# A change to a kernel

A Trainium2 kernel in raw Bass. Each change is traced through the code before it is run; then its result is given, and at the end why.

## The inputs

From the reference program:

~~~python
D_MODEL = 1024
BATCH = 1
SEQ = 256
DEPTH = 2
N_HEADS = 16
HEAD_DIM = D_MODEL // N_HEADS
Q_CHUNK = 64
NEG_INF = -1e30
LN_EPS = 1e-5
MOBA_BLOCK = 256
MOBA_TOPK = 3
NSA_KV_HEADS = 4
NSA_GROUP = N_HEADS // NSA_KV_HEADS
CMP_LEN = 32
CMP_STRIDE = 16
CMP_HIDDEN = 256
SLC_BLOCK = 64
SLC_TOPN = 16
SLC_LOCAL = 2
WINDOW = 512
REL_BUCKETS = 32
REL_MAX_DIST = 128
N_EXPERTS = 32
N_GROUPS = 8
EXPERTS_PER_GROUP = N_EXPERTS // N_GROUPS
TOP_K = 2
D_EXPERT = 512
MOE_BLOCK = 128
N_MOBA_LAYERS = (DEPTH + 1) // 2
N_NSA_LAYERS = DEPTH // 2
DEEPNORM_ALPHA = (2 * DEPTH) ** 0.25
DEEPNORM_BETA = (8 * DEPTH) ** -0.25
kernel_name = 'moba_nsa_deepnorm_grouped_moe'
_drawn_inputs = setup_inputs
def setup_inputs(seed: int = 0) -> dict:
    key = jax.random.key(seed)
    ks = jax.random.split(key, 20)
    nrm = lambda k, shape, s: jax.random.normal(k, shape, jnp.float32) * s
    HD = N_HEADS * HEAD_DIM
    d_in_nsa = HD + 6 * NSA_KV_HEADS * HEAD_DIM + 3 * N_HEADS
    return dict(
        x=nrm(ks[0], (BATCH, SEQ, D_MODEL), 1.0),
        rel_bias=nrm(ks[1], (REL_BUCKETS, N_HEADS), 0.5),
        router_w=nrm(ks[2], (D_MODEL, N_EXPERTS), D_MODEL ** -0.5),
        router_b=nrm(ks[3], (N_EXPERTS,), 0.01),
        ln_g=1.0 + nrm(ks[4], (DEPTH, 2, D_MODEL), 0.05),
        ln_b=nrm(ks[5], (DEPTH, 2, D_MODEL), 0.05),
        moba_w_in=nrm(ks[6], (N_MOBA_LAYERS, D_MODEL, 3 * HD), D_MODEL ** -0.5),
        moba_w_out=nrm(ks[7], (N_MOBA_LAYERS, HD, D_MODEL), DEEPNORM_BETA * HD ** -0.5),
        nsa_w_in=nrm(ks[8], (N_NSA_LAYERS, D_MODEL, d_in_nsa), D_MODEL ** -0.5),
        nsa_w_out=nrm(ks[9], (N_NSA_LAYERS, HD, D_MODEL), DEEPNORM_BETA * HD ** -0.5),
        nsa_pos_k=nrm(ks[10], (N_NSA_LAYERS, CMP_LEN, HEAD_DIM), 0.1),
        nsa_pos_v=nrm(ks[11], (N_NSA_LAYERS, CMP_LEN, HEAD_DIM), 0.1),
        nsa_ck_w1=nrm(ks[12], (N_NSA_LAYERS, CMP_LEN * HEAD_DIM, CMP_HIDDEN), (CMP_LEN * HEAD_DIM) ** -0.5),
        nsa_ck_w2=nrm(ks[13], (N_NSA_LAYERS, CMP_HIDDEN, HEAD_DIM), CMP_HIDDEN ** -0.5),
        nsa_cv_w1=nrm(ks[14], (N_NSA_LAYERS, CMP_LEN * HEAD_DIM, CMP_HIDDEN), (CMP_LEN * HEAD_DIM) ** -0.5),
        nsa_cv_w2=nrm(ks[15], (N_NSA_LAYERS, CMP_HIDDEN, HEAD_DIM), CMP_HIDDEN ** -0.5),
        moe_w_gate=nrm(ks[16], (DEPTH, N_EXPERTS, D_MODEL, D_EXPERT), D_MODEL ** -0.5),
        moe_w_up=nrm(ks[17], (DEPTH, N_EXPERTS, D_MODEL, D_EXPERT), D_MODEL ** -0.5),
        moe_w_down=nrm(ks[18], (DEPTH, N_EXPERTS, D_EXPERT, D_MODEL), DEEPNORM_BETA * D_EXPERT ** -0.5),
    )
def setup_inputs(seed=0):
    import zlib
    import numpy as np
    out = dict(_drawn_inputs(seed))
    spreads = {}
    factors = {'nsa_pos_k': 25.074, 'nsa_pos_v': 2.732}
    for name, (base, spread) in spreads.items():
        noise = np.random.default_rng([zlib.crc32(name.encode()), seed]).standard_normal(out[name].shape)
        drawn = base * np.exp(spread * noise) if base else spread * noise
        out[name] = __import__('jax').numpy.asarray(drawn.astype(out[name].dtype))
    for name, factor in factors.items():
        out[name] = (out[name] * factor).astype(out[name].dtype)
    return out
~~~

## The kernel

This version passes the check below. Parts that the changes do not touch are left out, as marked.

~~~python
from contextlib import ExitStack
import numpy as np
import concourse.bass as bass
from concourse import mybir
F32 = mybir.dt.float32
I32 = mybir.dt.int32
U32 = mybir.dt.uint32
ALU = mybir.AluOpType
ACT = mybir.ActivationFunctionType
AX = mybir.AxisListType.X
P = 128
D = 1024
SEQ = 256
NT = SEQ // P
KT = D // P
# ... lines 16 to 23 left out
E, EG, NG = 32, 4, 8
# ... lines 25 to 40 left out
def t5_buckets(n):
    exact = BUCKETS // 2
    nf = np.maximum(n, 1).astype(np.float32)
    large = exact + (np.log(nf / np.float32(exact)) / np.float32(np.log(MAX_DIST / exact))
                     * (BUCKETS - exact)).astype(np.int32)
    return np.where(n < exact, n, np.minimum(large, BUCKETS - 1))
def shape_tables():
    p = np.arange(P)
    cols = {}
    cols["ident"] = np.eye(P)
    cols["upto"] = (p[:, None] <= p[None, :]).astype(float)
    cols["ones"] = np.ones((P, P))
    cols["slot2"] = np.tile(np.arange(P), (P, 1))
    e = np.arange(E)
# ... lines 55 to 61 stand in the diff
    cols["unseen"] = np.where(seen, 0.0, NEG).reshape(P, -1)
    dist = np.arange(BIAS_W) - (P - 1)
    hot = np.zeros((P, BIAS_W))
    hot[t5_buckets(np.maximum(dist, 0)), np.arange(BIAS_W)] = dist >= 0
    hot[BUCKETS] = dist < 0
    cols["bucket"] = hot
    at, place = 0, {}
    for name, c in cols.items():
        place[name] = (at, at + c.shape[1])
        at += c.shape[1]
    return np.ascontiguousarray(np.concatenate(list(cols.values()), 1), dtype=np.float32), place
# ... lines 73 to 75 left out
def build(nc, x_in, rel_bias, router_w, router_b, ln_g, ln_b, moba_w_in, moba_w_out, nsa_w_in, nsa_w_out,
# ... lines 77 to 79 left out
    with ctx:
        def sb(name, shape, dt=F32):
            return ctx.enter_context(nc.sbuf_tensor(name, shape, dt))
# ... lines 83 to 86 left out
        ring = sb("ring", [P, NSLOT, SLOT])
        xs = sb("xs", [P, NT, D])
        acc = sb("acc", [P, NT, D])
        norm_w = sb("norm_w", [P, 2, D])
        bias = sb("bias", [P, HEADS, SEQ])
        xT = sb("xT", [P, KT, SEQ])
        work = sb("work", [P, 4 * 2048])
        tab = sb("tab", [P, place["bucket"][0]])
        softmax_area = sb("softmax_area", [P, SLOT])
        probs = softmax_area[:, 0:18 * P].rearrange("p (j k) -> p j k", k=3 * P)
        probsT = softmax_area[:, 18 * P:30 * P].rearrange("p (j k) -> p j k", k=3 * P)
        rel_w = sb("rel_w", [BUCKETS + 1, HEADS])
        router = sb("router", [P, (KT - 1) * E + P])
        router_bias = sb("router_bias", [P, E])
        logit_bias = sb("logit_bias", [P, E])
        norm_cols = sb("norm_cols", [P, 2, LAYERS, KT])
        pos_cols = sb("pos_cols", [P, 2, 16])
        nsa_area = sb("nsa_area", [P, SLOT // 2])
# ... lines 105 to 113 left out
        cmp_max = sb("cmp_max", [P, NT, HEADS])
        cmp_sum = sb("cmp_sum", [P, NT, HEADS])
        job_max = sb("job_max", [P, 3, 2, NT])
        job_sum = sb("job_sum", [P, 3, 2, NT])
        job_scale = sb("job_scale", [P, 3, 2, NT])
        stats = sb("stats", [P, NT, 12])
        moments = sb("moments", [P, NT, 2])
        rstd = sb("rstd", [P, NT])
# ... lines 122 to 127 stand in the diff
        ordered = sb("ordered", [P, NT, 2, E])
        crowd_key = sb("crowd_key", [P, 2, E])
        crowd_sorted = sb("crowd_sorted", [P, E])
        order = sb("order", [P, E], U32)
        expert_cap = sb("expert_cap", [P, E])
        crowded = sb("crowded", [P, 1])
        crowded_i = sb("crowded_i", [P, 1], I32)
        bank = [ctx.enter_context(nc.psum_tensor(f"bank{i}", [P, 512], F32)) for i in range(8)]
# ... lines 136 to 138 left out
        def table(name, n=P):
            a, b = place[name]
            return tab[0:n, a:b]
        ident = table("ident")
# ... lines 143 to 146 left out
        qT = work[:, 0:2048].rearrange("p (m q) -> p m q", q=SEQ)
        kT = work[:, 2048:4096].rearrange("p (m q) -> p m q", q=SEQ)
        v_tok = work[:, 4096:6144].rearrange("p (k n) -> p k n", k=NT)
        oT = work[:, 6144:8192].rearrange("p (m q) -> p m q", q=SEQ)
        HALF_K = KT // 2
        x_sums = [part.rearrange("p (t q) -> p t q", q=P) for part in
                  (acc[:, 0, 512:D], acc[:, 1, 512:D], work[:, 6144:6656], work[:, 6656:7168])]
        v_w_sums = [part.rearrange("p (t n) -> p t n", n=512) for part in
                    (softmax_area[:, 0:2048], softmax_area[:, 2048:4096], nsa_area[:, :])]
        nsa_kT = work[:, 2048:4096].rearrange("p (b k q) -> p b k q", b=2, k=KV)
        nsa_v = work[:, 4096:5120].rearrange("p (b k n) -> p b k n", b=2, k=NT)
        cmp_p = work[:, 5120:6144].rearrange("p (t h n) -> p t h n", t=NT, n=32)
        cmp_sT = work[:, 6144:7168].rearrange("p (b n) -> p b n", b=2)
        cmp_pT = acc[:, 0, :].rearrange("p (g q) -> p g q", g=KV)
        cmp_in = acc[:, :, :].rearrange("p t d -> p (t d)").rearrange("p (b l n) -> p b l n", b=2, l=16)
        xsP = acc[:, :, :].rearrange("p k (t d) -> p k t d", t=KT)
        total = xs
        xgT_wide = work[:, 2048:4096].rearrange("p (t s) -> p t s", s=GSLOTS)
        xgT_narrow = work[:, 2048:3072].rearrange("p (t s) -> p t s", s=P)
        y_slot = work[:, 4096:5120]
        silu = work[:, 5632:6144]
# ... lines 168 to 174 stand in the diff
        pick_wT_1 = work[:, 7808:8064].rearrange("p (t q) -> p t q", t=NT)
        hidT = work[:, 7296:7808].rearrange("p (m s) -> p m s", s=P)
        hidT_narrow = work[:, 7296:7552].rearrange("p (m s) -> p m s", s=2 * CAP_NARROW)
        pick = work[:, 5120:5632].rearrange("p (t s) -> p t s", t=NT)
        ov_xgT = xgT_narrow
        ov_yT = work[:, 0:1024].rearrange("p (t s) -> p t s", s=P)
        ov_pick = pick[:, :, 0:P]
        router_t = router[:, 0:KT * E].rearrange("p (t n) -> p t n", t=KT)
        router_tmp = work[:, 7808:8064].rearrange("p (t n) -> p t n", t=KT)
        router_red = work[:, 8064:8128]
        small = work[:, 6656:6784].rearrange("p (k t g) -> p k t g", t=NT, g=NG)
        def cols(w, c):
# ... lines 187 to 189 left out
        moba_uses = [cols(moba_w_in[0], c) for c in (0, 2, 4, 5, 1, 3)] + [rows(moba_w_out[0], c) for c in (0, 1)]
        cmp_w1 = [w[0].rearrange("(l p) n -> p l n", p=P) for w in (nsa_ck_w1, nsa_cv_w1)]
        nsa_uses = ([cols(nsa_w_in[0], c) for c in (2, 0, 1)] + cmp_w1 + [cols(nsa_w_in[0], c) for c in (3, 4)]
# ... lines 193 to 202 left out
        spare_parts = {SPARE_SLOTS[0]: [work[:, 0:2048], xT[:, :, :].rearrange("p t q -> p (t q)")],
                       SPARE_SLOTS[1]: [nsa_area[:, :], norm_w[:, :, :].rearrange("p w d -> p (w d)")]}
        split_parts = [work[:, 3072:4096], xs[:, :, :].rearrange("p t d -> p (t d)"), slot_views[BIAS_SLOT][:, 3 * D:4 * D]]
# ... lines 206 to 305 left out
        logits_ready, logits_shifted, logits_exp = sem("logits_ready"), sem("logits_shifted"), sem("logits_exp")
# ... lines 307 to 401 left out
        def _(sp):
            def ring_free(u):
                key = use_before[ring_order[u]]
                if key:
                    sp.wait_ge(*freed(key))
            def load_fixed(l, n, src):
# ... lines 408 to 410 left out
                sp.dma_start(dst, src).then_inc(loaded[slot_no(u)], 16)
# ... lines 412 to 418 left out
            def load_use(l, i, j, experts):
                kind, e = PAIR_USES[j]
                u = ring_use["pair", l, i, j]
                if i == PAIRS - 1 and kind == "down":
                    ring_free(u)
                    dst, src = slot_for(kind, slot_no(u)), weights_of(l, kind, experts[e])
                    sp.dma_start(dst[:, 0:FT // 2, :], src[:, 0:FT // 2, :]).then_inc(last_half, 16)
                    seconds.append((u, dst, src))
                    if e == 1:
                        for u, dst, src in seconds:
                            sp.dma_start(dst[:, FT // 2:FT, :], src[:, FT // 2:FT, :]).then_inc(loaded[slot_no(u)], 16)
# ... lines 430 to 434 left out
                if before == ("pair", l, 1, 5):
                    (shared, shared_dst, shared_src), = shared_quarter
                    sp.wait_ge(down_done[l], downs_through(1))
                    sp.dma_start(shared_dst[:, 6:KT, :], shared_src[:, 6:KT, :]).then_inc(loaded[slot_no(shared)], 16)
                    shared_quarter.clear()
                cuts = refill_cuts(before)
                if len(cuts) > 2:
                    _, _, i_before, j_before = before
                    in_parts.append((u, dst, src))
                    if j_before % 2:
                        for n in range(1, len(cuts)):
                            for u, dst, src in in_parts:
                                if ring_order[u][2:] == (1, 5) and n == 1:
                                    continue
                                if n + 1 < len(cuts):
                                    sp.wait_ge(part_done, 7 * l + parts_done(i_before, j_before, n))
# ... lines 451 to 457 left out
                                sp.dma_start(part, src[:, x:y, :]).then_inc(loaded[slot_no(u)], 16)
# ... lines 459 to 461 left out
                sp.dma_start(dst, src).then_inc(loaded[slot_no(u)], 16)
            def load_spare(l, j, half):
# ... lines 464 to 466 left out
                sp.dma_start(spare_parts[s][half].rearrange("p (t n) -> p t n", t=KT // 2),
                             weights_of(l, kind, 2 + e)[:, at, :]).then_inc(loaded[s], 16)
            def load_bias_slot(l, a, b, part):
                u = ring_use["pair", l, 0, 4]
                sp.dma_start(part.rearrange("p (t n) -> p t n", t=b - a), weights_of(l, "down", 0)[:, a:b, :]).then_inc(loaded[slot_no(u)], 16)
            def load_split(l, n):
                part = split_parts[n]
                a, b = ((0, 1), (1, FT - 1), (FT - 1, FT))[n]
                sp.dma_start(part.rearrange("p (t n) -> p t n", t=b - a), weights_of(l, "down", 2)[:, a:b, :]).then_inc(loaded[SPLIT_SLOT], 16)
            def load_first_quarter(l):
                u = ring_use["pair", l, 1, 5]
                sp.wait_ge(part_done, 7 * l + 1)
                sp.dma_start(slot_for("down", slot_no(u))[:, 0:1, :], weights_of(l, "down", 3)[:, 0:1, :]).then_inc(loaded[slot_no(u)], 16)
            def load_experts(l):
                for j in range(4):
                    load_use(l, 0, j, (0, 1))
                sp.wait_ge(scores_read[l], len(job_pairs[l]))
                load_bias_slot(l, 0, FT - 1, slot_views[BIAS_SLOT][:, 0:3 * D])
                load_spare(l, 2, 0)
                load_split(l, 0)
                load_split(l, 2)
                load_use(l, 0, 5, (0, 1))
                load_bias_slot(l, FT - 1, FT, y_slot)
                load_spare(l, 3, 0)
                for j in range(2):
# ... lines 492 to 498 stand in the diff
                load_first_quarter(l)
                load_use(l, 1, 5, (2, 3))
                sp.wait_ge(order_ready, 4 * (l + 1))
                for i in range(FIXED // 2, PAIRS):
                    n = sorted_at(i)
                    experts = [sp.value_load(order[0:1, n + e:n + e + 1], min_val=0, max_val=E - 1) for e in range(2)]
                    for j in range(USES_PER_PAIR):
                        load_use(l, i, j, experts)
            for tt in range(NT):
                sp.dma_start(xs[:, tt, :], x_in[0, tt * P:(tt + 1) * P, :]).then_inc(x_loaded[tt], 16)
            for l, uses in enumerate((moba_uses, nsa_uses)):
                for n, src in enumerate(uses):
                    if l and n == 6:
                        sp.wait_ge(dist_stored, 16)
                        sp.wait_ge(*freed(bias_before))
                        sp.dma_start(bias[:, :, :], dist_windows()).then_inc(bias_reloaded, 16)
# ... lines 515 to 517 left out
                    for k, (a, b) in enumerate(FIRST_PARTS):
                        sp.dma_start(ring[:, 0, :].rearrange("p (t n) -> p t n", t=KT)[:, a:b, :], src[:, a:b, :]).then_inc(first_loaded[k], 16)
                load_experts(l)
                sp.wait_ge(flag_ready, l + 1)
                flag = sp.value_load(crowded_i[0:1, 0:1], min_val=0, max_val=1)
                with sp.If(flag > 0):
                    for j in range(USES_PER_PAIR):
                        sp.wait_ge(*pair_freed(l, j, PAIRS - 1))
                    with sp.Fori(0, E) as e:
                        sp.wait_ge(ov_pe[l], e * OV_PE + 1)
                        for s, kind in enumerate(("gate", "up", "down")):
                            sp.dma_start(slot_for(kind, s), weights_of(l, kind, e)).then_inc(ov_loaded[l], 16)
                    sp.wait_ge(ov_pe[l], E * OV_PE + 1)
                with sp.Else():
                    sp.nop()
            for tt in range(NT):
                for k, part in enumerate(last_parts(1, tt)):
                    sp.wait_ge(normed_tiles, norm_tiles(1, 1, tt) + k)
                    sp.dma_start(out[0, tt * P:(tt + 1) * P, part], xs[:, tt, part]).then_inc(stored, 16)
            sp.wait_ge(stored, 16 * (NT + 1))
        @block.gpsimd
        def _(pool):
# ... lines 540 to 542 left out
            nc.gpsimd.memset(router[:, KT * E:], 0.0).then_inc(pads_ready, 1)
            pool.wait_ge(first_loaded[1], 16)
            pool.dma_start(router[:, 0:KT * E].rearrange("p (t n) -> p t n", t=KT),
# ... lines 546 to 572 left out
            def scale_probs(l):
                for s in range(len(job_pairs[l])):
                    pool.wait_ge(scale_ready[l], s + 1)
                    pr = probs[:, 2 * (s % 3) + 1, 0:P]
                    nc.gpsimd.tensor_scalar(pr, pr, job_scale[:, s % 3, 1, 0:1], None, ALU.mult).then_inc(probs_pool[l], 1)
# ... lines 578 to 580 left out
                    n = sorted_at(at // 2) + at % 2
                    e = pool.value_load(order[0:1, n:n + 1], min_val=0, max_val=E - 1)
                    nc.gpsimd.tensor_copy(ordered[:, :, :, at:at + 1],
                                          assigned[:, :, :, bass.ds(e, 1)]).then_inc(ordered_ready, 1)
            load_norm(0)
            for l in range(LAYERS):
                if l:
                    nc.gpsimd.memset(cmp_in[:, :, :, KV * N_CMP:], 0.0).then_inc(pads_ready, 1)
                scale_probs(l)
# ... lines 590 to 596 stand in the diff
        @block.tensor
        def _(pe):
            mm, tr = nc.tensor.matmul, nc.tensor.transpose
            def arrived(l, n):
                u = ring_use["fixed", l, n, 0]
                pe.wait_ge(loaded[slot_no(u)], loads_through(u))
            def transpose_x(n, tt, of=xs):
                after(pe, xT_copied, 2 * (NT * n + tt))
# ... lines 605 to 615 left out
            def project_T(l, g, w, lhs_cols):
                proj_bank_free(l, g)
                for n, pick_cols in enumerate(lhs_cols):
                    for t in range(KT):
                        last = mm(bank[g % 2][:, n * SEQ:(n + 1) * SEQ], pick_cols(w, t), xT[:, t, :],
                                  start=(t == 0), stop=(t == KT - 1))
                return last
            def project_tok(l, g, w, tt, width=512):
                proj_bank_free(l, g)
                for t in range(KT):
                    last = mm(bank[g % 2][:, 0:width], xT[:, t, tt * P:(tt + 1) * P], w[:, t, 0:width],
# ... lines 627 to 630 left out
            def attention(l, job, project, compressed=None, transpose_cmp=None):
                n_steps = len(job_pairs[l])
                for s in range(n_steps + 3):
                    if s < n_steps:
# ... lines 635 to 639 left out
                        for a in range(2):
                            mm(bank[2 + a][:, 0:P], both[a]["q"][:, 0:P], both[a]["k"][:, 0:P], start=True, stop=True)
                        for a in range(2):
                            last = mm(bank[2 + a][:, P:3 * P], both[a]["q"][:, P:SEQ], both[a]["k"], start=True, stop=True)
# ... lines 644 to 666 left out
                    if 0 <= s - 3:
# ... lines 668 to 683 left out
                        for a in range(2):
                            mm(ps[a][:, 0:SEQ], both[a]["v"](0), pt[a][:, 0:SEQ], start=br == 0 and not compressed, stop=False)
                        for a in range(2):
                            last = mm(ps[a][:, P:SEQ], both[a]["v"](1), pt[a][:, SEQ:3 * P], start=False, stop=final)
# ... lines 688 to 690 left out
            def out_product(l, m, tt, n):
                return mm(bank[2 * tt + n][:, :], oT[:, m, tt * P:(tt + 1) * P], out_weights(l, m)[:, n * 512:(n + 1) * 512],
# ... lines 693 to 718 left out
            def sum_router(l, b):
                pe.wait_ge(router_sums, l + 1)
                mm(bank[b][:, 0:2 * E], table("ones"), router_red, start=True, stop=True).then_inc(router_psum, 1)
            def spread_row(l, r):
                if r == 0:
                    pe.wait_ge(rows_loaded, 32 * (l + 1))
                at = slice(32 * r, 32 * r + 1)
                mm(bank[2][:, :], table("ones")[at, :], norm_rows[at, :], start=True, stop=True).then_inc(row_psum, 1)
                pe.wait_ge(row_copied, len(ROW_PAIRS) * l + r + 1)
            def keep_warm(n, width=512):
                for _ in range(n):
                    mm(bank[2][:, 0:width], ident, tab[:, 0:width], start=True, stop=True)
            def route_tokens(l):
                def logits(tt, a, b):
                    for t in range(a, b):
                        last = mm(bank[6][:, tt * P:(tt + 1) * P], xT[:, t, tt * P:(tt + 1) * P], router[:, t * E:t * E + P],
                                  start=(t == 0), stop=(t == KT - 1))
                    return last
                pe.wait_ge(router_ready, l + 1)
                pe.wait_ge(small_loaded, SMALL_LOADS)
                pe.wait_ge(pads_ready, 2)
                xT_here(2 * l + 1, 0)
# ... lines 741 to 750 stand in the diff
                mm(bank[7][:, E:2 * E], table("ones"), chosen[:, 0, :], start=False, stop=True).then_inc(ranks_ready, 1)
                mm(bank[4][:, 0:E], table("ones"), chosen[:, 0, :], start=True, stop=False)
                mm(bank[4][:, 0:E], table("ones"), chosen[:, 1, :], start=False, stop=True).then_inc(ranks_ready, 1)
            SPREAD_BANKS = [4, 0, 1, 7]
            def acc_to_psum(l):
                pe.wait_ge(acc_added[l], 4 * (PAIRS - 1))
                pe.wait_ge(pickwT_ready[l], PAIRS)
                for k, b in enumerate(LAST_BANKS):
                    tt, n = divmod(k, 2)
                    mm(bank[b][:, :], ident, total[:, tt, n * 512:(n + 1) * 512], start=True, stop=False)
            def gather(l, g, part, halves=(0, 1)):
                if part == 0 and 0 in halves:
                    if g == 0:
                        keep_warm(1, 256)
# ... lines 765 to 767 left out
                for half in halves:
# ... lines 769 to 778 left out
                    for n in range(2):
                        t = 4 * part + 2 * half + n
                        for tt in range(NT):
                            last = mm(bank[b][:, n * slots:(n + 1) * slots], xsP[:, tt, t, :], pick[:, tt, 0:slots],
# ... lines 783 to 798 left out
            def gate_up(l, i):
                at, cap = slots_of(i)
                for k, done, free in ((0, gate_done, silu_ready), (1, up_done, hid_ready)):
# ... lines 802 to 811 left out
                    for t in range(KT):
                        if k == 0 and t in (0, 2, 4, 6):
                            pe.wait_ge(xg_act[l] if t in (2, 6) else xg_dve[l], 2 * group_of[i] + 1 + t // 4)
                        for part in range(parts):
                            for e in range(2):
                                row = 64 * part + cap * e
                                last = mm(bank[2 + k][row:row + cap, 0:width], xgT_of(group_of[i])[:, t, at + e * cap:at + (e + 1) * cap],
# ... lines 819 to 822 left out
            def transpose_hidden(l, i):
# ... lines 824 to 828 left out
                else:
                    for m in range(FT):
                        for half in range(2):
                            at = slice(64 * half, 64 * half + 64)
                            last = mm(bank[4][at, m * 64:(m + 1) * 64], hid[at, m:FF // 2:FT], ident[at, at], start=True, stop=True)
# ... lines 834 to 841 left out
            def down(l, i):
# ... lines 843 to 849 left out
                if i < 2:
                    for m in range(FT):
                        for n in range(2):
                            for e in range(2):
                                last = mm(bank[5 + n][e * CAP_WIDE:(e + 1) * CAP_WIDE, :], hidT[:, m, e * CAP_WIDE:(e + 1) * CAP_WIDE],
# ... lines 855 to 860 left out
                if i in WIDE_PAIRS:
                    for n in range(2):
                        for m in range(FT):
                            for e in range(2):
                                last = mm(bank[5 + n][e * CAP_WIDE:(e + 1) * CAP_WIDE, :], hidT[:, m, e * CAP_WIDE:(e + 1) * CAP_WIDE],
# ... lines 866 to 868 left out
                for m in range(FT):
                    if i == PAIRS - 1 and m == FT // 2:
                        keep_warm(LAYERS - l)
                        w = [weights(l, i, 4 + e) for e in range(2)]
                    for n in range(2):
                        for e in range(2):
                            row = 64 * n + CAP_NARROW * e
                            last = mm(bank[5][row:row + CAP_NARROW, :],
# ... lines 877 to 879 left out
            def spread(l, i):
# ... lines 881 to 885 left out
                for k, b in enumerate(SPREAD_BANKS if i < PAIRS - 1 else LAST_BANKS):
                    tt, n = divmod(k, 2)
                    if i in WIDE_PAIRS:
                        mm(bank[b][:, :], picksT(i)[:, tt, :], y_slot[:, n * 512:(n + 1) * 512], start=True, stop=True).then_inc(spread_ready[l], 1)
                    else:
                        rows_n = slice(64 * n, 64 * (n + 1))
                        mm(bank[b][:, :], pick_wT[rows_n, tt, :], y_slot[rows_n, 0:512],
                           start=i < PAIRS - 1, stop=True).then_inc(spread_ready[l], 1)
            def experts(l):
# ... lines 895 to 933 left out
                if l + 1 < LAYERS:
                    keep_warm(4)
# ... lines 936 to 1045 left out
            mm(bank[6][0:HEADS, 0:BIAS_W], rel_w[:, :], bucket_rows, start=True, stop=True).then_inc(dist_ready, 1)
# ... lines 1047 to 1097 left out
            def first_tiles(tt, g):
                w = nsa_slot(slot8, 0)
                for n in range(2):
                    for t in range(KT):
                        last = mm(bank[g][:, n * SEQ + tt * P:n * SEQ + (tt + 1) * P], tile_cols(2 * g + n)(w, t),
                                  xT[:, t, tt * P:(tt + 1) * P], start=(t == 0), stop=(t == KT - 1))
# ... lines 1104 to 1125 left out
            for lp in range(16):
                for b in range(2):
                    last = mm(bank[2][CMP_ROWS * b:CMP_ROWS * (b + 1), 0:CMP_HID], cmp_in[:, b, lp, :], nsa_slot(slot16, 3 + b)[:, lp, :],
# ... lines 1129 to 1137 left out
            for f in range(2):
                for hp in (0, DH):
                    mm(bank[4][hp:hp + DH, 0:P], cmp_w2[:, 0, f, :], cmp_hidT[:, f, :], start=(f == 0), stop=(f == 1))
            for hkv in range(KV):
                at = CMP_ROWS + hkv * N_CMP
                for f in range(2):
                    for g in range(GROUP):
                        last = mm(bank[5][32 * g:32 * g + N_CMP, hkv * DH:(hkv + 1) * DH],
# ... lines 1146 to 1151 left out
            for hkv in range(KV):
                for g in range(GROUP):
                    half = slice(DH * (g % 2), DH * (g % 2) + DH)
                    last = mm(bank[2 + hkv // 2][32 * g:32 * g + 32, hkv % 2 * SEQ:(hkv % 2 + 1) * SEQ],
# ... lines 1156 to 1181 left out
            def compressed(h, ps):
                hkv, g = divmod(h, GROUP)
                at = slice(32 * g, 32 * g + N_CMP)
                return mm(ps, cmp_val[at, hkv, :], cmp_pT[at, hkv, :], start=True, stop=False)
# ... lines 1186 to 1191 left out
        def _(dve):
            v = nc.vector
            links = [0]
            def link(ins):
                links[0] += 1
                ins.then_inc(dve_chain, 1)
                dve.wait_ge(dve_chain, links[0])
            def softmax_steps(l, scale):
                n_steps = len(job_pairs[l])
                def scale_job(j):
                    dve.wait_ge(exp_ready[l], j + 1)
                    ins = v.reciprocal(job_scale[:, j % 3, :, :], job_sum[:, j % 3, :, :])
                    if scale:
                        link(ins)
                        ins = v.tensor_tensor(job_scale[:, j % 3, :, :], job_scale[:, j % 3, :, :], scale(*job_pairs[l][j]), ALU.mult)
                    ins.then_inc(scale_ready[l], 1)
                    dve.wait_ge(scale_ready[l], j + 1)
                    for a, tt, x, y in ((0, 0, 0, P), (0, 1, P, 3 * P), (1, 1, P, 3 * P)):
                        pr = probs[:, 2 * (j % 3) + a, x:y]
                        last = v.tensor_scalar(pr, pr, job_scale[:, j % 3, a, tt:tt + 1], None, ALU.mult)
                    last.then_inc(probs_dve[l], 1)
                for s in range(n_steps + 4):
# ... lines 1214 to 1217 left out
                    if s < n_steps:
# ... lines 1219 to 1221 left out
                        for a in range(2):
                            for tt, (x, y) in enumerate(((0, P), (P, 3 * P))):
                                last = v.tensor_tensor_reduce(
                                    out=probs[:, 2 * (s % 3) + a, x:y], in0=bank[2 + a][:, x:y], in1=bias_for(2 * m + a, tt),
                                    scale=1.0, scalar=-3e38, op0=ALU.add, op1=ALU.max, accum_out=job_max[:, s % 3, a, tt:tt + 1])
                        last.then_inc(scores_read[l], 1)
                        dve.wait_ge(scores_read[l], s + 1)
                        v.tensor_scalar(job_max[:, s % 3, :, :], job_max[:, s % 3, :, :], -1.0, None, ALU.mult).then_inc(max_ready[l], 1)
# ... lines 1230 to 1246 left out
            def add_piece(l, tt, n):
                dve.wait_ge(mix_ready, 4 * l + (1 if tt == 0 else 3 + n))
                part = slice(n * 512, (n + 1) * 512)
                v.scalar_tensor_tensor(acc[:, tt, part], xs[:, tt, part], ALPHA, bank[2 * tt + n][:, :], ALU.mult, ALU.add).then_inc(mix_added, 1)
            def count_half(tt, n):
                return v.bn_stats(stats[:, tt, 6 * n:6 * n + 6], acc[:, tt, n * 512:(n + 1) * 512])
            def variance(tt):
                link(v.bn_aggr(moments[:, tt, :], stats[:, tt, :]))
                v.tensor_scalar(rstd[:, tt:tt + 1], moments[:, tt, 1:2], EPS, None, ALU.add).then_inc(var_ready, 1)
            def fold_router(l):
                def cols_of(w):
                    return norm_cols[:, w, l, :].unsqueeze(2).to_broadcast([P, KT, E])
# ... lines 1259 to 1261 left out
                link(v.tensor_tensor(router_tmp, router_t, cols_of(1), ALU.mult))
                link(v.tensor_reduce(router_red[:, E:2 * E], over_t(router_tmp), AX, ALU.add))
                link(v.tensor_tensor(router_t, router_t, cols_of(0), ALU.mult))
                v.tensor_reduce(router_red[:, 0:E], over_t(router_t), AX, ALU.add).then_inc(router_sums, 1)
            def centre_router(l, b):
                dve.wait_ge(router_psum, l + 1)
                v.tensor_tensor(logit_bias[:, :], router_bias[:, :], bank[b][:, E:2 * E], ALU.add)
                v.scalar_tensor_tensor(router_t, bank[b][:, 0:E].unsqueeze(1).to_broadcast([P, KT, E]), -1.0 / D, router_t,
                                       ALU.mult, ALU.add).then_inc(router_ready, 1)
            def norm_tile(l, n, tt):
                k = norm_tiles(l, n, tt)
                dve.wait_ge(norm_loaded, 32 * (l + 1))
                v.scalar_tensor_tensor(xs[:, tt, :], acc[:, tt, :], moments[:, tt, 0:1], norm_w[:, 0, :], ALU.subtract, ALU.mult)
                dve.wait_ge(std_ready, k)
                link(v.reciprocal(rstd[:, tt:tt + 1], rstd[:, tt:tt + 1]))
                v.scalar_tensor_tensor(xs[:, tt, :], xs[:, tt, :], rstd[:, tt:tt + 1], norm_w[:, 1, :], ALU.mult, ALU.add).then_inc(normed_tiles, 1)
            def attention_norm(l):
                for tt in range(NT):
                    for n in range(2):
                        add_piece(l, tt, n)
                        dve.wait_ge(mix_added, 4 * l + 2 * tt + n + 1)
                        last = count_half(tt, n)
                    link(last)
                    variance(tt)
                    norm_tile(l, 0, tt)
            def route_tokens(l):
# ... lines 1288 to 1295 stand in the diff
                link(v.tensor_reduce(one[:, 0, :], pr, AX, ALU.max))
# ... lines 1297 to 1337 stand in the diff
                v.tensor_tensor(pick[:, :, 0:slots_in(g)].rearrange("p t (e s) -> p t e s", s=cap),
                                table("slot2")[:, 1:1 + cap].unsqueeze(1).unsqueeze(1).to_broadcast([P, NT, 2 * n, cap]),
                                slots[:, :, 2 * first:2 * (first + n)].unsqueeze(3).to_broadcast([P, NT, 2 * n, cap]),
                                ALU.is_equal).then_inc(pick_ready[l], 1)
            def crowding(l):
                counts = bank[4][:, 0:E]
                dve.wait_ge(ranks_ready, 2 * l + 2)
                key, rest = crowd_key[:, 0, :], crowd_key[:, 1, :]
                link(v.tensor_tensor(key, counts, table("count_unit"), ALU.mult))
                link(v.tensor_tensor(key, key, table("expert"), ALU.add))
                for r in range(4):
# ... lines 1349 to 1351 left out
                    if r < 3:
                        link(v.match_replace(rest, eight, key if r == 0 else rest, -1.0))
                fewest = crowd_sorted[:, 2 * len(WIDE_PAIRS) - FIXED - 1:2 * len(WIDE_PAIRS) - FIXED]
                link(v.tensor_scalar(expert_cap[:, :], key, fewest, float(CAP_WIDE - CAP_NARROW), ALU.is_ge, ALU.mult))
                link(v.tensor_tensor(expert_cap[:, :], expert_cap[:, :], table("least_cap"), ALU.add))
                link(v.tensor_tensor(rest, counts, expert_cap[:, :], ALU.subtract))
                link(v.tensor_reduce(crowded[:, :], rest, AX, ALU.max))
                link(v.tensor_scalar(crowded[:, :], crowded[:, :], 0.0, None, ALU.is_gt))
                v.tensor_copy(crowded_i[:, :], crowded[:, :]).then_inc(flag_ready, 1)
            def experts(l):
                def hidden(i):
# ... lines 1363 to 1365 left out
                    v.tensor_tensor(hid[:, 0:n], silu[:, 0:n], bank[3][:, 0:n], ALU.mult).then_inc(hid_ready[l], 1)
                def add(i):
                    after(dve, acc_added[l], 4 * i)
                    for k, b in enumerate((4, 0, 1, 7)):
# ... lines 1370 to 1372 left out
                        if i == 0:
                            token = xsP[:, tt, :, n * 64:(n + 1) * 64].rearrange("p t d -> p d t")
                            v.scalar_tensor_tensor(c.rearrange("p (d t) -> p d t", t=KT), token, ALPHA,
                                                   bank[b][:, :].rearrange("p (d t) -> p d t", t=KT), ALU.mult, ALU.add).then_inc(acc_added[l], 1)
                            continue
                        v.tensor_tensor(c, c, bank[b][:, :], ALU.add).then_inc(acc_added[l], 1)
# ... lines 1379 to 1386 left out
                def weigh(i):
                    at, cap = slots_of(i)
                    ws = weight if i < FIXED // 2 else ordered[:, :, 1, :]
# ... lines 1390 to 1393 left out
                    for again in range(1 if i in WIDE_PAIRS else 2):
                        last = v.tensor_tensor(pick_w[:, :, 64 * again:64 * again + 2 * cap].rearrange("p t (e s) -> p t e s", s=cap),
                                               pick[:, :, at:at + 2 * cap].rearrange("p t (e s) -> p t e s", s=cap),
                                               ws[:, :, 2 * i:2 * i + 2].unsqueeze(3).to_broadcast([P, NT, 2, cap]), ALU.mult)
# ... lines 1398 to 1408 left out
                for i in range(PAIRS):
# ... lines 1410 to 1417 left out
                    if i == PAIRS - 1:
                        add(i - 1)
                    if i == 2:
                        add(0)
# ... lines 1422 to 1429 left out
                    if i < PAIRS - 1:
                        add(i - 1)
# ... lines 1432 to 1442 left out
            def overflow(l):
                with dve.If(flag[l] > 0):
# ... lines 1445 to 1449 left out
                    with dve.Fori(0, E) as e:
                        for r in range(2):
# ... lines 1452 to 1455 left out
                            v.scalar_tensor_tensor(route[:, 6, :, :], slot_of, -float(P * r + 1), expert_cap[:, :].unsqueeze(1).to_broadcast([P, NT, E]),
                                                   ALU.add, ALU.subtract).then_inc(ov_dve[l], 1)
                            dve.wait_ge(ov_dve[l], n + 1)
                            v.tensor_tensor(ov_pick, table("slot2").unsqueeze(1).to_broadcast([P, NT, P]),
                                            route[:, 6, :, bass.ds(e, 1)].to_broadcast([P, NT, P]), ALU.is_equal).then_inc(ov_chain[l], 1)
                            dve.wait_ge(ov_chain[l], e * 2 + r + 1)
                            v.tensor_tensor(pick_w, ov_pick, weight[:, :, bass.ds(e, 1)].to_broadcast([P, NT, P]),
                                            ALU.mult).then_inc(ov_dve[l], 1)
# ... lines 1464 to 1467 left out
                            v.tensor_tensor(hid, silu, bank[3][:, :], ALU.mult).then_inc(ov_dve[l], 1)
# ... lines 1469 to 1472 left out
                            for tt in range(NT):
                                for c in range(2):
                                    a = total[:, tt, c * 512:(c + 1) * 512]
                                    last = v.tensor_tensor(a, a, bank[6 * (1 - tt) + c][:, :], ALU.add)
# ... lines 1477 to 1486 left out
            def expert_norm(l):
                for tt in range(NT):
# ... lines 1489 to 1494 left out
                    else:
                        dve.wait_ge(act_stats, ACT_STATS * (l + 1))
                        v.scalar_tensor_tensor(rstd[:, 1:2], squares[:, 0:1], EPS, squares[:, 1:2], ALU.add, ALU.add).then_inc(var_ready, 1)
                    k = norm_tiles(l, 1, tt)
                    dve.wait_ge(row_copied, len(ROW_PAIRS) * (l + 1))
                    for n in range(2):
                        part = slice(n * 512, (n + 1) * 512)
                        v.scalar_tensor_tensor(acc[:, tt, part], bank[LAST_BANKS[2 * tt + n]][:, :],
                                               neg_mean[:, 2:3] if tt else moments[:, tt, 0:1],
                                               norm_w[:, 0, part], ALU.add if tt else ALU.subtract, ALU.mult)
                    dve.wait_ge(std_ready, k)
                    link(v.reciprocal(rstd[:, tt:tt + 1], rstd[:, tt:tt + 1]))
# ... lines 1507 to 1512 stand in the diff
                              bank[FIRST_BANKS[tt] + 1][:, :].rearrange("p (t q) -> p t q", q=P)).then_inc(xT_copied, 1)
            def moba_copy(g):
                hh, kind = divmod(g // 2, 2)
                dve.wait_ge(proj_ready[0], g + 1)
                if kind == 0:
                    ins = v.tensor_scalar(qT[:, 4 * hh:4 * hh + 2, :].rearrange("p m q -> p (m q)"), bank[0][:, :], DH ** -0.5, None, ALU.mult)
                else:
                    ins = v.tensor_copy(kT[:, 4 * hh:4 * hh + 2, :].rearrange("p m q -> p (m q)"), bank[0][:, :])
# ... lines 1521 to 1524 left out
            def add_x_blocks():
                dve.wait_ge(xT_copied, 2 * NT)
                x11, x12, x21, x22 = [xT[:, HALF_K * k:HALF_K * (k + 1), tt * P:(tt + 1) * P] for tt in range(NT) for k in range(2)]
                v.tensor_tensor(x_sums[2], x11, x21, ALU.subtract)
                link(v.tensor_tensor(x_sums[0], x21, x22, ALU.add))
# ... lines 1530 to 1543 left out
            def add_values():
                def add(out, value, b, values_added):
                    after(dve, v_added, values_added)
                    v.tensor_tensor(out, value, bank[b][:, :], ALU.add).then_inc(v_added, 1)
# ... lines 1548 to 1550 left out
                add(c22, c11, 5, 0)
                add(c11, c11, 1, 0)
                add(c21, c22, 4, 1)
                dve.wait_ge(v_psum, 3)
                add(c12, c22, 0, 1)
                dve.wait_ge(v_psum, 4)
                add(c21, c21, 1, 3)
                add(c22, c12, 1, 4)
                dve.wait_ge(v_psum, 5)
                add(c12, c12, 5, 4)
# ... lines 1561 to 1572 left out
            def nsa_copy(g):
# ... lines 1574 to 1576 left out
                elif g < 7:
                    c = g // 2 - 2
                    ins = v.tensor_scalar(qT[:, 4 * c + 2:4 * c + 4, :].rearrange("p m q -> p (m q)"), bank[0][:, :], DH ** -0.5, None, ALU.mult)
# ... lines 1580 to 1584 left out
            link(v.tensor_scalar(gates[:, :, :], gates[:, :, :], 1.0, None, ALU.add))
# ... lines 1586 to 1591 left out
            for b in range(2):
                last = v.tensor_tensor(cin[:, b, :, :], cin[:, b, :, :], pos_cols[:, b, :].unsqueeze(2).to_broadcast([P, 16, KV * N_CMP]), ALU.add)
# ... lines 1594 to 1608 left out
            for tt in range(NT):
                unseen = table("unseen")[:, 16 * tt:16 * tt + N_CMP].unsqueeze(1).to_broadcast([P, HEADS, N_CMP])
                link(v.tensor_tensor(cp[:, tt, :, :], bank[6 + tt][:, :].rearrange("p (h n) -> p h n", n=32)[:, :, 0:N_CMP], unseen, ALU.add))
            link(v.tensor_reduce(cmp_max[:, :, :], cp, AX, ALU.max))
            v.tensor_tensor(cp, cp, cmp_max[:, :, :].unsqueeze(3).to_broadcast([P, NT, HEADS, N_CMP]), ALU.subtract).then_inc(cs_centred, 1)
            dve.wait_ge(cs_exp, 1)
            link(v.tensor_reduce(cmp_sum[:, :, :], cp, AX, ALU.add))
            link(v.reciprocal(cmp_sum[:, :, :], cmp_sum[:, :, :]))
            gate3 = gates[:, :, :].rearrange("p t (h b) -> p t h b", b=3)
            link(v.tensor_tensor(cmp_sum[:, :, :], cmp_sum[:, :, :], gate3[:, :, :, 0], ALU.mult))
            for tt in range(NT):
                seen_tt = table("seen")[:, 16 * tt:16 * tt + N_CMP].unsqueeze(1).to_broadcast([P, HEADS, N_CMP])
                link(v.tensor_tensor(cp[:, tt, :, :], cp[:, tt, :, :], seen_tt, ALU.mult))
            v.tensor_tensor(cp, cp, cmp_sum[:, :, :].unsqueeze(3).to_broadcast([P, NT, HEADS, N_CMP]), ALU.mult).then_inc(cp_ready, 1)
# ... lines 1623 to 1630 left out
        def _(act):
            s_ = nc.scalar
            act.dma_start(tab[:, 0:P], tables[:, 0:P]).then_inc(ident_loaded, 16)
            def xT_copy(n, tt):
                for half in range(2):
                    act.wait_ge(xT_ready, 2 * (NT * n + tt) + half + 1)
                    s_.copy(xT[:, 4 * half:4 * half + 4, tt * P:(tt + 1) * P],
                            bank[4 + half][:, :].rearrange("p (t q) -> p t q", q=P)).then_inc(xT_copied, 1)
            def softmax_steps(l):
                n_steps = len(job_pairs[l])
                for s in range(n_steps + 2):
# ... lines 1642 to 1644 left out
                    if s < n_steps:
                        act.wait_ge(max_ready[l], s + 1)
                        for a in range(2):
                            for tt, (x, y) in enumerate(((0, P), (P, 3 * P))):
                                pr = probs[:, 2 * (s % 3) + a, x:y]
                                last = s_.activation(pr, pr, ACT.Exp, bias=job_max[:, s % 3, a, tt:tt + 1],
# ... lines 1651 to 1675 left out
            def norm(l, n):
                for tt in range(NT):
# ... lines 1678 to 1684 left out
                    s_.activation(rstd[:, tt:tt + 1], rstd[:, tt:tt + 1], ACT.Sqrt).then_inc(std_ready, 1)
# ... lines 1686 to 1692 left out
            def route_tokens(l):
                act.wait_ge(logits_shifted, l + 1)
                s_.activation(route[:, 0, :, :], route[:, 0, :, :], ACT.Exp).then_inc(logits_exp, 1)
# ... lines 1696 to 1850 left out
~~~

## The check

Each version is built for the chip and then run in the instruction-level simulator with its race detector on. The run must end, and the outputs must be finite and agree with the reference within bounds. A version can fail by a data race, a semaphore race, a deadlock, NaN or inf, wrong values, a read of memory that it has not written, or a refusal by the build. The simulator fills memory that was never written with NaN and refuses most reads of bytes that still belong to an earlier tile.

## Change 1, to the kernel above

~~~diff
--- before.py
+++ after.py
@@ -55,7 +55,6 @@
     cols["count_unit"] = np.tile(np.where(e < FIXED, 0, E), (P, 1))
     cols["expert"] = np.tile(e, (P, 1))
     cols["least_cap"] = np.tile(np.where(e < FIXED, CAP_WIDE, CAP_NARROW), (P, 1))
-    cols["first8"] = np.tile(NG - np.arange(NG), (P, 1))
     q = np.arange(NT)[None, :, None] * P + p[:, None, None]
     seen = np.arange(16)[None, None, :] * CMP_STRIDE + CMP_LEN - 1 <= q
     cols["seen"] = seen.reshape(P, -1)
@@ -122,6 +121,7 @@
         neg_mean = sb("neg_mean", [P, 5])
         squares = sb("squares", [P, 2])
         one = sb("one", [P, 8, NT])
+        best_group = sb("best_group", [P, NT, NG])
         chosen = sb("chosen", [P, NT, E])
         assigned = sb("assigned", [P, NT, 2, E])
         slot_of, weight = assigned[:, :, 0, :], assigned[:, :, 1, :]
@@ -168,7 +168,7 @@
         hid = silu
         route = work[:, 6144:6656].rearrange("p (k t e) -> p k t e", t=NT, e=E)
         pair_sum = work[:, 7552:7600].rearrange("p (t g k) -> p t g k", t=NT, k=3)
-        pair_max = work[:, 7600:7632].rearrange("p (k t g) -> p k t g", k=2, t=NT)
+        pair_max = work[:, 7600:7632].rearrange("p (t g k) -> p t g k", t=NT, k=2)
         best8 = work[:, 7632:7648].rearrange("p (t k) -> p t k", t=NT)
         pick_w = work[:, 6784:7040].rearrange("p (t s) -> p t s", t=NT)
         pick_wT = work[:, 7040:7296].rearrange("p (t q) -> p t q", t=NT)
@@ -492,7 +492,7 @@
                     load_use(l, 1, j, (2, 3))
                 sp.wait_ge(normed_tiles, norm_tiles(l, 0, NT - 1))
                 load_spare(l, 3, 1)
-                sp.wait_ge(logits_ready, l + 1)
+                sp.wait_ge(logits_ready, NT * (l + 1))
                 load_spare(l, 2, 1)
                 sp.wait_ge(xsP_ready, NT * (l + 1))
                 load_split(l, 1)
@@ -590,7 +590,7 @@
                 order_columns(l)
                 load_norm_rows(l)
                 if l + 1 < LAYERS:
-                    pool.wait_ge(logits_ready, l + 1)
+                    pool.wait_ge(logits_ready, NT * (l + 1))
                     pool.dma_start(router_t, router_w.rearrange("(p t) n -> p t n", t=KT)).then_inc(small_loaded, 16)
                     load_nsa()
                     load_norm(l + 1)
@@ -741,10 +741,10 @@
                 logits(0, 0, KT // 2)
                 pe.wait_ge(mix_added, 4 * l + 4)
                 transpose_x(2 * l + 1, 1, acc)
-                logits(0, KT // 2, KT)
+                logits(0, KT // 2, KT).then_inc(logits_ready, 1)
                 xT_here(2 * l + 1, 1)
                 logits(1, 0, KT).then_inc(logits_ready, 1)
-                keep_warm(5)
+                keep_warm(4)
                 pe.wait_ge(chosen_ready, l + 1)
                 both = chosen[:, :, :].rearrange("p t e -> p (t e)")
                 mm(bank[7][:, 0:2 * E], table("upto"), both, start=True, stop=False)
@@ -1288,8 +1288,8 @@
                 def wide(x):
                     return x.unsqueeze(2).to_broadcast([P, NT, E])
                 pr = route[:, 0, :, :]
-                dve.wait_ge(logits_ready, l + 1)
                 for tt in range(NT):
+                    dve.wait_ge(logits_ready, NT * l + tt + 1)
                     last = v.scalar_tensor_tensor(pr[:, tt, :], bank[6][:, tt * P:tt * P + E], rstd[:, tt:tt + 1], logit_bias[:, :],
                                                   ALU.mult, ALU.add)
                 link(last)
@@ -1297,41 +1297,34 @@
                 v.tensor_tensor(pr, pr, wide(one[:, 0, :]), ALU.subtract).then_inc(logits_shifted, 1)
                 dve.wait_ge(logits_exp, l + 1)
                 g4 = pr.rearrange("p t (g e) -> p t g e", e=EG)
-                for a in range(2):
-                    v.tensor_tensor(pair_sum[:, :, :, a], g4[:, :, :, 2 * a], g4[:, :, :, 2 * a + 1], ALU.add)
-                    last = v.tensor_tensor(pair_max[:, a, :, :], g4[:, :, :, 2 * a], g4[:, :, :, 2 * a + 1], ALU.max)
-                link(last)
-                link(v.tensor_tensor(pair_sum[:, :, :, 2], pair_max[:, 0, :, :], pair_max[:, 1, :, :], ALU.add))
+                v.tensor_tensor(pair_sum[:, :, :, 0:2], g4[:, :, :, 0::2], g4[:, :, :, 1::2], ALU.add)
+                link(v.tensor_tensor(pair_max, g4[:, :, :, 0::2], g4[:, :, :, 1::2], ALU.max))
+                link(v.tensor_tensor(pair_sum[:, :, :, 2], pair_max[:, :, :, 0], pair_max[:, :, :, 1], ALU.add))
                 link(v.tensor_reduce(small[:, 0, :, :], pair_sum, AX, ALU.max))
-                link(v.tensor_reduce(one[:, 3, :], small[:, 0, :, :], AX, ALU.max))
+                link(v.tensor_reduce(best_group[:, :, 0], small[:, 0, :, :], AX, ALU.max))
                 for tt in range(NT):
-                    last = v.scalar_tensor_tensor(small[:, 1, tt, :], small[:, 0, tt, :], one[:, 3, tt:tt + 1], table("first8"),
-                                                  ALU.is_equal, ALU.mult)
-                link(last)
-                link(v.tensor_reduce(one[:, 4, :], small[:, 1, :, :], AX, ALU.max))
-                for tt in range(NT):
-                    last = v.tensor_scalar(small[:, 2, tt, :], small[:, 1, tt, :], one[:, 4, tt:tt + 1], -4.0, ALU.is_lt, ALU.mult)
+                    last = v.match_replace(small[:, 1, tt, :], best_group[:, tt, :], small[:, 0, tt, :], 100.0)
                 link(last)
                 cand = route[:, 1, :, :]
-                link(v.tensor_tensor(cand.rearrange("p t (g e) -> p t g e", e=EG), g4,
-                                     small[:, 2, :, :].unsqueeze(3).to_broadcast([P, NT, NG, EG]), ALU.add))
+                link(v.scalar_tensor_tensor(cand.rearrange("p t (g e) -> p t g e", e=EG),
+                                            small[:, 1, :, :].unsqueeze(3).to_broadcast([P, NT, NG, EG]), -100.0, g4, ALU.add, ALU.add))
                 for tt in range(NT):
                     last = v.max(best8[:, tt, :], cand[:, tt, :])
                 link(last)
-                v.tensor_tensor(one[:, 6, :], best8[:, :, 0], best8[:, :, 1], ALU.add)
                 link(v.memset(best8[:, :, 2:8], 9.0))
                 for tt in range(NT):
                     last = v.match_replace(route[:, 2, tt, :], best8[:, tt, :], cand[:, tt, :], -16.0)
                 link(last)
                 v.tensor_scalar(chosen[:, :, :], route[:, 2, :, :], -16.0, None, ALU.is_equal).then_inc(chosen_ready, 1)
+                link(v.tensor_tensor(one[:, 6, :], best8[:, :, 0], best8[:, :, 1], ALU.add))
                 link(v.reciprocal(one[:, 7, :], one[:, 6, :]))
                 dve.wait_ge(chosen_ready, l + 1)
-                link(v.tensor_tensor(route[:, 3, :, :], cand, chosen[:, :, :], ALU.mult))
-                link(v.tensor_tensor(weight, route[:, 3, :, :], wide(one[:, 7, :]), ALU.mult))
+                v.tensor_tensor(route[:, 3, :, :], cand, chosen[:, :, :], ALU.mult)
                 dve.wait_ge(ranks_ready, 2 * l + 1)
                 ranks = bank[7][:, 0:NT * E].rearrange("p (t e) -> p t e", e=E)
                 link(v.tensor_tensor(slot_of, ranks, chosen[:, :, :], ALU.mult))
                 choice(l, 0)
+                link(v.tensor_tensor(weight, route[:, 3, :, :], wide(one[:, 7, :]), ALU.mult))
             def choice(l, g):
                 first, n, cap = GROUPS[g]
                 slots = slot_of if first + n <= FIXED // 2 else ordered[:, :, 0, :]
@@ -1507,6 +1500,7 @@
                     for part in last_parts(l, tt):
                         v.scalar_tensor_tensor(xs[:, tt, part], acc[:, tt, part], rstd[:, tt:tt + 1], norm_w[:, 1, part],
                                                ALU.mult, ALU.add).then_inc(normed_tiles, 1)
+            link(v.memset(best_group[:, :, :], 9.0))
             for tt in range(NT):
                 dve.wait_ge(xT_ready, 2 * tt + 2)
                 v.tensor_copy(xT[:, 4:8, tt * P:(tt + 1) * P],
~~~

### Trace

1. Hunks in order.
   - Table `first8` goes, so `tab` loses 8 columns.
   - SBUF `best_group` [P, 2, 8] is added.
   - `pair_max` becomes (t g k) over the same 32 columns, work 7600:7632.
   - SP and Pool waits on `logits_ready` go from l+1 to NT*(l+1).
   - PE increments `logits_ready` after the tile 0 logits as well, and `keep_warm` goes from 5 to 4.
   - DVE waits once per tile, at NT*l+tt+1, before reading `bank[6]`.
   - The group choice on DVE is rewritten with `match_replace` and `best_group`. The `one[:, 6, :]` sum and the `weight` product move later.
   - A memset of `best_group` to 9.0 is added near the start of the DVE stream.

2. Removal of `first8`. `keep_warm` reads `tab[:, 0:512]`. The first four tables, `ident`, `upto`, `ones` and `slot2`, are 128 columns each, which is 512, so its bytes do not move. `place` is recomputed from `cols`, so later tables follow. The printed use of `first8` goes with it; a use in lines left out cannot be checked. Space: +64 bytes for `best_group` and -32 for the table, a net 32 bytes per partition. That growth is small.

3. Counts of `logits_ready`. PE now gives two increments per layer. Layer 0: tile 0 makes it 1, tile 1 makes it 2. Layer 1: 3 and 4. SP and Pool wait for 2 in layer 0, and SP for 4 in layer 1, which mean both tiles as before. DVE waits 1, 2, then 3, 4. All increments come from PE in order, since MATMULs complete in program order, so no wait can be met by the wrong one. No printed wait is left on the old number.

4. Who writes `best_group` before it is read? `link(v.memset(best_group[:, :, :], 9.0))` stands at the DVE top level before the first transposes are copied, and its link waits for completion. The `tensor_reduce` then writes column 0 of each tile with the group maximum and is linked, so the `match_replace` sees one maximum and seven 9.0s. In layer 1 columns 1 to 7 still hold 9.0 and column 0 is rewritten. Nothing printed writes there otherwise.

5. Values of the group choice. After `logits_shifted` and Exp, each entry is in (0, 1], so a group score is at most 2 and never 9.0 or 100.0. The `match_replace` puts 100.0 over the best score. It takes its operands in the order already used for `route[:, 2, tt, :]`: output, values to match, data, replacement. Then `cand` is (100 - 100) + g4 = g4 exactly in the chosen group, and at most 2 - 100 + 1 = -97 elsewhere. The top two of `v.max` therefore lie in the chosen group. No other entry equals -16, so `is_equal` picks exactly two.

6. `pair_max` and `pair_sum`. `g4[:, :, :, 0::2]` is [P, 2, 8, 2], as are `pair_sum[:, :, :, 0:2]` and `pair_max`. Slot 0 holds entries 0 and 1, slot 1 entries 2 and 3, as in the removed loop. The maximum of three is still the sum of the group's two largest: either within a pair, or the two pair maxima. All are SBUF fp32 operands. The unlinked sum precedes the linked max and is read only after the link and a further one.

7. Moved instructions. `one[:, 6, :]` reads `best8` columns 0 and 1, while the memset touches 2 to 7, so the values survive; it is linked before the reciprocal. `route[:, 3, :, :]` is written unlinked, but `slot_of` follows with a link on the strict FIFO engine, and `weight` comes after that and after `choice`. Could Pool copy `weight` too early? `order_columns` loads `order` by value, and `order` comes out of the crowding work. The lines that wait there and the call order are left out, so this stays without a printed close; no fault is shown.

8. Fewer warm matmuls: `keep_warm` writes only `bank[2]` and carries no increment. Nothing counts them.

9. The split wait on `bank[6]`. PE issues
   `logits(0, KT // 2, KT).then_inc(logits_ready, 1)`, then `xT_here(2 * l + 1, 1)`, then `logits(1, 0, KT).then_inc(logits_ready, 1)`.
   The output of `logits` is `bank[6][:, tt * P:(tt + 1) * P]`: columns 0:128 for tile 0, 128:256 for tile 1. Both are fp32, bytes 0 to 1023 of one 2 KiB bank, on all four quadrants.
   DVE waits `logits_ready` >= 1 in layer 0 and reads `bank[6][:, 0:32]`.
   Does anything order that read before or after the second tile's eight matmuls? At value 1 only tile 0 is complete. PE waits next in `xT_here`, for copies of transposed tile 1; the printed DVE read increments nothing there. Its increment `logits_shifted` comes much later, after both tiles. In the other direction DVE asks for 1, not 2. The old line `dve.wait_ge(logits_ready, l + 1)` supplied that order and has been removed.

10. Does the disjoint column range save it? Data are not damaged as bytes: tile 1's `start=True` clears written-bits over the bank, but tile 0's group has finished accumulating, and cleared bits leave data alone. The Trainium skill's PSUM page, however, states that a TensorE write and a VectorE read of one bank and quadrant at once raise `PSUM_COLLISION`, disjoint columns included, and that guarding must be by bank and quadrant, not by address. Here all four quadrants are shared, so neither condition for safety holds.

11. Could timing keep them apart? DVE reaches this read after its normalisation of tile 1 in `attention_norm`, while PE transposes and multiplies tile 1. DVE may come late enough that tile 1 is done, but that is no wait. In layer 1 the same lines run with 3 and 4. Elsewhere in the routing, the ranks in `bank[7]` and the counts in `bank[4]` are read only after a wait that covers both writes of the bank.

12. Weighing. The arithmetic, initialisation and counts close. What stands open is the unordered pair on `bank[6]`: DVE reading tile 0's logits against PE writing tile 1's. If the race detector judges PSUM by bank, it meets this in layer 0, before any output. If it judges by bytes, or only by actual overlap in time, the version could pass, since the results are right. The forecast is a data race in the form of a PSUM bank conflict.

Verdict before the run: it fails with a data race (chance of passing: 37 in 100).

### Result

The version failed with a data race.

~~~text
PsumBankConflict: PSUM bank conflict (core 0): DVE READ(bank6) and the earlier PE WRITE(bank6) both use PSUM bank 6, partitions 0-31, and nothing orders them: the earlier instruction is PE instruction #350 and engine DVE is only synchronized with PE instructions through #342.
Prior Instruction I-2819 :  PE Matmult out=[dt.float32@bank6_set+128:[[512, 128], [1, 128]]] in=[dt.float32@router_set+224:[[352, 128], [1, 128]], dt.float32@xT_set+1920:[[2048, 128], [1, 128]]] start_tensor_calc=False stop_tensor_calc=True tile_size=(128, 128) tile_position=(0, 0)  update:S[logits_ready]++1
Current Instruction I-8242 : DVE TensorScalarPtr wait:S[logits_ready]>=1 out=[dt.float32@work_set+6144:[[8192, 128], [1, 32]]] in=[dt.float32@bank6_set:[[512, 128], [1, 32]], dt.float32@rstd_set:[[2, 128], [1, 1]], dt.float32@logit_bias_set:[[32, 128], [1, 32]]] op0=AluOpType.mult reverse0=False op1=AluOpType.add reverse1=False apply_transpose=False is_tensor_scalar_addr=False is_scalar_tensor_tensor=True is_tensor_tensor_scan=False negate_second_output=False 
~~~

## Trying a fix

Step 9 found this: DVE I-8242 reads `bank6` after `logits_ready` >= 1, synchronized only through PE #342, unordered with tile 1's final matmul #350. Separate banks keep the split wait; `bank[3]` is free after PE's `mix_added` wait. Ranks and counts need no mending, by step 11.

~~~diff
--- before.py
+++ after.py
@@ -732,5 +732,5 @@
                 def logits(tt, a, b):
                     for t in range(a, b):
-                        last = mm(bank[6][:, tt * P:(tt + 1) * P], xT[:, t, tt * P:(tt + 1) * P], router[:, t * E:t * E + P],
+                        last = mm(bank[6 - 3 * tt][:, tt * P:(tt + 1) * P], xT[:, t, tt * P:(tt + 1) * P], router[:, t * E:t * E + P],
                                   start=(t == 0), stop=(t == KT - 1))
                     return last
@@ -1291,5 +1291,5 @@
                 for tt in range(NT):
                     dve.wait_ge(logits_ready, NT * l + tt + 1)
-                    last = v.scalar_tensor_tensor(pr[:, tt, :], bank[6][:, tt * P:tt * P + E], rstd[:, tt:tt + 1], logit_bias[:, :],
+                    last = v.scalar_tensor_tensor(pr[:, tt, :], bank[6 - 3 * tt][:, tt * P:tt * P + E], rstd[:, tt:tt + 1], logit_bias[:, :],
                                                   ALU.mult, ALU.add)
                 link(last)
~~~

Tile 0 stays in `bank[6]`; tile 1 moves to `bank[3]`. PE's wait for `mix_added` at 4l+4 covers DVE's earlier read there, and DVE waits for tile 1 before reading. PE waits for `chosen_ready` before later work reuses `bank[3]`. Counts and space do not change. A left-out use of `bank[3]`, or a fault behind this one in the new group choice, remains the risk; a pass is likely. Chance of passing: 86 in 100.

The patched version passed the check.

The run bears out the cause: with the tiles in banks 6 and 3 the detector found no unordered pair. The patch cures the fault without an added wait and keeps the split wait, at the price of a second bank. That `bank[3]` is free rested partly on left-out lines; this run showed no conflict there, though the patched version was not run on a chip. The other hunks were not tested alone.

## Why change 1 failed

The Trainium skill's PSUM page gives the rule: a TensorE write and a VectorE read of one bank and quadrant at once raise `PSUM_COLLISION`, disjoint columns included. Before the change, the single increment after tile 1 and the wait `dve.wait_ge(logits_ready, l + 1)` kept both reads behind all the logits. On a chip the read of tile 0's logits could come back wrong where the two overlap; that was not run.

The trace in hindsight. The forecast was right, by the real cause. Step 9 decided it, with the wait of 1 against tile 1's eight matmuls, and step 10 supplied the bank rule.

Step 12 left open whether the detector judges by bank or by bytes; the message settles it by bank, needing only that nothing orders the pair. The patched version keeps the rest of the change, so step 7's doubt about Pool copying `weight` showed no fault in that run.

Left-out lines carried step 7's order of the crowding work and step 9's remark on `xT_here`. Step 11's guess about when DVE arrives was rightly given no weight as an order.

To carry over. When one wait is split so that an engine reads part of a PSUM bank earlier, check that every access by another engine still to come in the same bank and quadrant is ordered after that read. Disjoint columns do not keep two engines apart there.
